# A change to a kernel

A Trainium2 kernel in Tile. Each change is traced through the code before it is run; then its result is given, and at the end why.

## The inputs

From the reference program:

~~~python
D_MODEL = 1024
BATCH = 1
SEQ = 2048
DEPTH = 1
D_MIX = 2 * D_MODEL
D_ATT = D_MIX // 2
ATT_HEAD_DIM = 64
ATT_HEADS = D_ATT // ATT_HEAD_DIM
ATT_STEPS = 128
DILATIONS = (1, 4, 16)
D_SSM = D_MIX - D_ATT
SSM_HEAD_DIM = 64
SSM_HEADS = D_SSM // SSM_HEAD_DIM
SSM_GROUPS = 2
SSM_STATE = 128
CONV_WIDTH = 4
CHUNK = 128
D_CONV = D_SSM + 2 * SSM_GROUPS * SSM_STATE
D_IN_PROJ = 4 * D_ATT + D_SSM + D_CONV + SSM_HEADS
SPLITS = (D_ATT, 2 * D_ATT, 3 * D_ATT, 4 * D_ATT, 4 * D_ATT + D_SSM, 4 * D_ATT + D_SSM + D_CONV)
NORM_EPS = 1e-5
kernel_name = 'hybrid_dilated_attn_ssd_block'
_drawn_inputs = setup_inputs
def setup_inputs(seed: int = 0) -> dict:
    key = jax.random.key(seed)
    ks = jax.random.split(key, 14)
    beta = (8.0 * DEPTH) ** -0.25
    f32 = jnp.float32
    x = jax.random.normal(ks[0], (BATCH, SEQ, D_MODEL), f32)
    col_scale = np.ones((D_IN_PROJ,), np.float32)
    col_scale[2 * D_ATT:3 * D_ATT] = beta
    col_scale[4 * D_ATT + D_SSM:4 * D_ATT + 2 * D_SSM] = beta
    w_in = jax.random.normal(ks[1], (DEPTH, D_MODEL, D_IN_PROJ), f32) * (D_MODEL ** -0.5) * jnp.asarray(col_scale)
    conv_w = jax.random.normal(ks[2], (DEPTH, CONV_WIDTH, D_CONV), f32) * (CONV_WIDTH ** -0.5)
    conv_b = 0.02 * jax.random.normal(ks[3], (DEPTH, D_CONV), f32)
    dt0 = jnp.exp(jax.random.uniform(ks[4], (DEPTH, SSM_HEADS), f32, math.log(1e-3), math.log(1e-1)))
    dt_bias = dt0 + jnp.log(-jnp.expm1(-dt0))
    a_log = jnp.log(jax.random.uniform(ks[5], (DEPTH, SSM_HEADS), f32, 1.0, 16.0))
    d_skip = 1.0 + 0.1 * jax.random.normal(ks[6], (DEPTH, SSM_HEADS), f32)
    att_norm_g = 1.0 + 0.1 * jax.random.normal(ks[7], (DEPTH, D_ATT), f32)
    ssm_norm_g = 1.0 + 0.1 * jax.random.normal(ks[8], (DEPTH, D_SSM), f32)
    w_out = jax.random.normal(ks[9], (DEPTH, D_MIX, D_MODEL), f32) * (D_MIX ** -0.5) * beta
    ln_g = 1.0 + 0.1 * jax.random.normal(ks[10], (DEPTH, D_MODEL), f32)
    ln_b = 0.02 * jax.random.normal(ks[11], (DEPTH, D_MODEL), f32)
    return {'x': x, 'w_in': w_in, 'conv_w': conv_w, 'conv_b': conv_b, 'dt_bias': dt_bias,
            'a_log': a_log, 'd_skip': d_skip, 'att_norm_g': att_norm_g, 'ssm_norm_g': ssm_norm_g,
            'w_out': w_out, 'ln_g': ln_g, 'ln_b': ln_b}
def setup_inputs(seed=0):
    import zlib
    import numpy as np
    out = dict(_drawn_inputs(seed))
    spreads = {}
    factors = {'conv_b': 3.806, 'ln_b': 2.849, 'd_skip': 2.683}
    for name, (base, spread) in spreads.items():
        noise = np.random.default_rng([zlib.crc32(name.encode()), seed]).standard_normal(out[name].shape)
        drawn = base * np.exp(spread * noise) if base else spread * noise
        out[name] = __import__('jax').numpy.asarray(drawn.astype(out[name].dtype))
    for name, factor in factors.items():
        out[name] = (out[name] * factor).astype(out[name].dtype)
    return out
~~~

## The kernel

This version passes the check below. Parts that the changes do not touch are left out, as marked.

~~~python
from contextlib import ExitStack
import numpy as np
import concourse.bass as bass
import concourse.tile as tile
from concourse import mybir
from concourse._compat import with_exitstack
F32 = mybir.dt.float32
F32R = mybir.dt.float32r
AF = mybir.ActivationFunctionType
OP = mybir.AluOpType
PSUM = bass.MemoryType.PSUM
DRAM = bass.MemoryType.DRAM
S = 2048
D = 1024
NR = 16
NJ = 128
# ... lines 17 to 22 left out
def hybrid_layer(ctx, tc, xT, xc, w52, wv, convw, convb, dtb, alog, dskp, gcol, wout,
                 lng, lnb, tabs, cst, out):
    nc = tc.nc
    def dap(t, off, ap):
        return bass.AP(tensor=t.tensor, offset=t.offset + off, ap=ap)
    ORDER = [*range(8, 16), *range(8)]
    consts = ctx.enter_context(tc.tile_pool(name="consts", bufs=1))
    dram = ctx.enter_context(tc.tile_pool(name="scr", bufs=1, space=DRAM))
    def dtile(name, shape):
        return dram.tile(shape, F32, name=name, tag=name)
    d_qh = [dtile(f"d_qh{i}", [128, S]) for i in range(8)]
    d_ql = [dtile(f"d_ql{i}", [128, S]) for i in range(8)]
    d_kh = [dtile(f"d_kh{i}", [128, S]) for i in range(8)]
# ... lines 36 to 41 stand in the diff
    d_T = {(p, n): dtile(f"d_T{p}{n}", [2, 128, 4, 512]) for p in range(2)
           for n in ("B11", "B21", "B22", "T1", "T2", "T3", "T4")}
    d_cu = [dtile(f"d_cu{i}", [128, 2, 512]) for i in range(12)]
    d_bc = [dtile(f"d_bc{g}", [128, 16, 2, 128]) for g in range(2)]
    d_cs = dtile("d_cs", [256, 128])
    d_us = [dtile(f"d_us{g}", [16, 128, 4, 128]) for g in range(2)]
    d_uh = [dtile(f"d_uh{g}", [4, 128, 2, 4, 128]) for g in range(2)]
# ... lines 49 to 57 left out
    gc = consts.tile([128, 16], F32, name="gc")
    def evac(i, o, a):
        if i % 2:
# ... lines 61 to 77 stand in the diff
            xh, xl = [[None, None] for k in range(8)], [[None, None] for k in range(8)]
            for i in range(2):
                for k in range(8):
                    xh[k][i] = xp.tile([128, 1024], F32R, name=f"xh{k}_{i}")
                    xl[k][i] = xp.tile([128, 1024], F32R, name=f"xl{k}_{i}")
            vw = {}
            COLS = ((0, 256), (256, 256), (512, 256), (768, 272))
# ... lines 85 to 91 stand in the diff
                vw[k] = (vh, vl)
            def v_mm(ps, pc, r, k):
                s = slice(r % 8 * NJ, r % 8 * NJ + NJ)
                h, l = xh[k][r // 8][:, s], xl[k][r // 8][:, s]
                ps = ps[:, 0:COLS[pc][1]]
# ... lines 97 to 101 left out
            def v_out(ps, pc, r):
                c0, w = COLS[pc][0], 256
                if pc == 3:
                    nc.vector.tensor_copy(dtj[:, 16 * r:16 * r + 16], ps[:, w:w + 16])
                r4, s4 = r // 4, r % 4
                if s4 == 0:
# ... lines 108 to 119 stand in the diff
                    nc.sync.dma_start(st[:, s], xT[k * 128:(k + 1) * 128, i * 1024:(i + 1) * 1024][:, s])
# ... lines 121 to 152 stand in the diff
                        if pc == 0:
                            load_x(k, i)
                        for r in range(8):
                            v_mm(pst[r], pc, 8 * i + r, k)
                    for r in range(8):
                        v_out(pst[r], pc, 8 * i + r)
                if pc == 0:
                    nc.sync.dma_start(ident, cst[:, 0:128])
                    nc.sync.dma_start(tri, cst[:, 128:256])
                    nc.sync.dma_start(cw, convw)
                    nc.sync.dma_start(cb, convb)
# ... lines 164 to 171 stand in the diff
        tp = c1.enter_context(tc.tile_pool(name="tp", bufs=1, reuse_waits="tile"))
        ev = c1.enter_context(tc.tile_pool(name="ev", bufs=6, reuse_waits="tile"))
        def token_side(p):
            T = []
            def step(nm):
                def f():
                    T.append([tp.tile([128, 4, 512], F32R, name=f"T{nm}{x}") for x in "hl"])
                    for a, t in enumerate(T[-1]):
                        nc.gpsimd.dma_start(t.rearrange("p k t -> p (k t)"),
# ... lines 181 to 212 stand in the diff
                    nc.tensor.matmul(ps, w[:, 0, k], th[:, k], start=start and k == 0, stop=False,
                                     skip_group_check=not start)
                    nc.tensor.matmul(ps, w[:, 0, k], tl[:, k], start=False, stop=False,
# ... lines 216 to 250 stand in the diff
                s = 512 * (2 * p + q)
                nc.sync.dma_start(d_za[i + ci][:, s:s + 512], e)
            return f
        def fin_qk(p, i, scale):
            dh, dl = (d_kh, d_kl) if scale == 1.0 else (d_qh, d_ql)
            def f(ci, q, e):
                hi = ev.tile([128, 512], F32R, name="ev")
                nc.scalar.activation(hi, e, AF.Copy, scale=scale)
                nc.vector.scalar_tensor_tensor(e, e, scale, hi.bitcast(F32), op0=OP.mult, op1=OP.subtract)
                s = slice(512 * (2 * p + q), 512 * (2 * p + q) + 512)
                nc.sync.dma_start(dh[i + ci][:, s], hi.bitcast(F32))
                nc.sync.dma_start(dl[i + ci][:, s], e)
            return f
        def fin_zs(p, i):
            t = cp.tile([128, 16, 2, 8, 8], F32, name="ez", bufs=1)
            def f(ci, q, e):
                nc.scalar.activation(t[:, :, ci, 4 * q:4 * q + 4].rearrange("p n r j -> p r n j"),
                                     e.rearrange("p (r n j) -> p r n j", r=4, j=8), AF.Silu)
                if (ci, q) == (1, 0):
                    nc.sync.dma_start(dap(d_zs[i // 4], 256 * p + i % 4 * 64,
                                          [[512, 128], [128 * 512, 16], [1, 128]]),
                                      t.rearrange("p n c r j -> p n (c r j)"))
            return f
        def fin_u(i):
            def f(ci, q, e):
                nc.sync.dma_start(d_cu[i + ci][:, q], e)
            return f
        def conv_tiles(i):
            U = []
            for ci in range(2):
                u = cp.tile([128, 19, NJ], F32, name="U", bufs=2)
                for tb in range(2):
                    nc.sync.dma_start(u[:, 3 + tb:19:4, :],
                                      d_cu[i + ci][:, tb].rearrange("p (s j) -> p s j", j=NJ))
                nc.sync.dma_start(u[:, 0, 1:NJ], d_cu[i + ci][:, 1, 3 * NJ:4 * NJ - 1])
                nc.gpsimd.memset(u[:, 0:3, 0:1], 0.0)
                U.append(u)
            return U
        def conv_fin(i, U):
# ... lines 290 to 320 stand in the diff
            nc.sync.dma_start(al, alog)
            bb = lambda a: a[:, None, :].to_broadcast([128, 16, 16])
            v3 = lambda a: a.rearrange("p (n h) -> p n h", h=16)
# ... lines 324 to 329 stand in the diff
            nc.scalar.activation(u, u, AF.Exp, scale=-1.0)
            z = dp.tile([128, 16, 16], F32, name="z")
            nc.vector.tensor_scalar(z, u, 2.0, None, op0=OP.add)
            nc.vector.reciprocal(z, z)
            nc.vector.tensor_tensor(z, z, u, op=OP.mult)
            z2 = dp.tile([128, 16, 16], F32, name="z2")
# ... lines 336 to 338 left out
            for m in (13, 11, 9, 7, 5, 3, 1):
                nc.vector.tensor_tensor(h, h, z2, op=OP.mult)
                nc.vector.tensor_scalar(h, h, 2.0 / m, None, op0=OP.add)
            nc.vector.tensor_tensor(h, h, z, op=OP.mult)
            nc.vector.tensor_scalar(xr, xr, 0.0, None, op0=OP.max)
            nc.vector.tensor_tensor(dts, xr, h, op=OP.add)
            nc.scalar.activation(al, al, AF.Exp)
# ... lines 346 to 351 stand in the diff
            nc.tensor.matmul(pc[:, 256:512], ones, a2, start=True, stop=True)
            nc.vector.tensor_copy(cs, v3(pc[:, 0:256]))
# ... lines 354 to 359 stand in the diff
                                    cs.rearrange("p n h -> p (n h)")[:, i * 128:(i + 1) * 128], ident)
# ... lines 361 to 452 stand in the diff
                    nc.sync.dma_start(d_uh[g][n][:, p], v4(t.bitcast(F32)))
        conv, zs = [("c", i) for i in range(0, 12, 2)], [("s", i) for i in range(0, 8, 2)]
        rest = []
        for i in range(0, 8, 2):
            rest += [("q", i), ("k", i), ("z", i)]
        one_ = [x for i in range(4) for x in (conv[i], zs[i])]
        jobs = [(0, x) for x in one_ + conv[4:]]
# ... lines 460 to 520 stand in the diff
        stp = c2.enter_context(tc.tile_pool(name="stp", bufs=2, side="right", reuse_waits="tile"))
        cm_ = c2.enter_context(tc.tile_pool(name="cm", bufs=1, side="right", reuse_waits="tile"))
        psN = c2.enter_context(tc.tile_pool(name="psN", bufs=2, space=PSUM, reuse_waits="tile"))
        io = c2.enter_context(tc.tile_pool(name="io", bufs=1, reuse_waits="tile"))
        psS = c2.enter_context(tc.tile_pool(name="psS", bufs=4, space=PSUM, reuse_waits="tile"))
        psT = c2.enter_context(tc.tile_pool(name="psT", bufs=2, space=PSUM, reuse_waits="tile"))
        f2 = lambda a: a.rearrange("p r j -> p (r j)")
        f4 = lambda a: a.rearrange("p a b j -> p (a b j)")
        def load_pair(pr):
            A = {"pr": pr, "num": [], "tab": {}, "v": {}, "q": {0: []}, "k": []}
            A["st"] = stp.tile([128, 192], F32, name="st")
            return A
        def load_qk(A):
            pr = A["pr"]
            for x, src, to in (("qh", d_qh, A["q"][0]), ("kh", d_kh, A["k"]),
                               ("ql", d_ql, A["q"][0]), ("kl", d_kl, A["k"])):
                t = (io if x[0] == "q" else qk[pr % 2]).tile([128, NR, NJ], F32R, name=x, bufs=1)
                nc.gpsimd.dma_start(f2(t), src[pr])
                to.append(t)
        def load_dil(A, d):
            pr = A["pr"]
            tb = A["tab"][d] = io.tile([128, 2, (128, 256, 256)[d]], F32, name=f"tb{d}", bufs=1)
            c0 = (512, 256, 0)[d]
            nc.sync.dma_start(tb, tabs[2 * pr:2 * pr + 2, :, c0:c0 + tb.shape[2]].rearrange("h p c -> p h c"))
            v = A["v"][d] = io.tile([128, 16, 128], F32, name="v", bufs=3)
            nc.gpsimd.dma_start(v, d_v[d][:, :, pr * 128:pr * 128 + 128].rearrange("b p e -> p b e"))
        def stat(A, k, d, h, blk):
            kh = 2 * k + h
            if d == 0:
                c = kh * 16 + blk
            elif d == 1:
# ... lines 552 to 554 left out
            return A["st"][:, c:c + 1]
# ... lines 556 to 569 left out
        def first(d, qd, b):
            return d == 0 or qd == 0 and (d == 1 or b == 0)
        def scores(A, d, qd, half):
            P = io.tile([128, 2, 2, 256], F32, name="P", bufs=3)
            tab = A["tab"][d]
            sp = [psS.tile([128, 512], F32, name="S") for h in range(2)]
# ... lines 576 to 595 left out
            for h in range(2):
                for b in range(2):
# ... lines 598 to 600 left out
                    c0 = 256 * b
# ... lines 602 to 612 left out
        def transposes(d, qd, half, P):
            pts = {}
            for which in (0, 1):
# ... lines 616 to 618 left out
                tp = psT.tile([128, 2, 2, 128], F32, name="T")
# ... lines 620 to 626 left out
        def values(A, d, qd, half, pts):
            if half == 0:
                if qd == 0:
                    A["num"].append(cm_.tile([128, NR, NJ], F32, name="num", bufs=6))
                A["N"] = psN.tile([128, 512], F32, name="N")
            nm, num, v = A["N"], A["num"][d], A["v"][d]
# ... lines 633 to 651 left out
        def statistics(A, part):
            pr, st, dst = A["pr"], A["st"], d_st[A["pr"]]
# ... lines 654 to 670 left out
        def weights(A, part):
            m_, s_ = A["cm"][:, :, 0], A["cm"][:, :, 1]
            if part == 0:
                mm = A["mm"] = cm_.tile([128, 32], F32, name="mm")
# ... lines 675 to 679 left out
            mm = A["mm"]
# ... lines 681 to 686 left out
        def combine(A, d):
            pr = A["pr"]
            last = pr == 7
# ... lines 690 to 692 left out
            acc = A.get("acc")
            if d < 3:
# ... lines 695 to 699 left out
                if d == 2 and last:
                    for i in range(4):
                        u7.append(io.tile([128, 2, 2, 128], F32, name="PT", bufs=4).rearrange("p a b t -> p (a b) t"))
# ... lines 703 to 718 left out
        W, SP, u7, free, os_ = {}, {}, [], [], []
        def big(name, dt=F32R):
            pool, n = ring[name]
            return f2(pool.tile([128, NR, NJ], dt, name=name.split("_")[0], bufs=n))
# ... lines 723 to 743 left out
        def split(n, br, cs=slice(0, 8)):
# ... lines 745 to 760 left out
        raw, sr = {}, {}
# ... lines 762 to 820 left out
        TA = 2
        E = mybir.EngineType
        with tc.manual_schedule(engines={E.PE, E.DVE, E.Activation, E.Pool}):
# ... lines 824 to 879 left out
            small = stp.tile([128, 192], F32, name="st")
# ... lines 881 to 931 left out
        steps = qpos[:, None] - kpos[None, :]
# ... lines 933 to 951 left out
    A = {}
# ... lines 953 to 970 left out
def kernel(**inputs):
# ... lines 972 to 975 left out
    args = [nc.dram_tensor(n, a.shape, mybir.dt.from_np(a.dtype), kind="ExternalInput").ap()
            for n, a in arrays.items()]
    args.append(nc.dram_tensor("out_0_dram", (S, D), F32, kind="ExternalOutput").ap())
# ... lines 979 to 983 left out
~~~

## The check

Each version is built for the chip and then run in the instruction-level simulator with its race detector on. The run must end, and the outputs must be finite and agree with the reference within bounds. A version can fail by a data race, a semaphore race, a deadlock, NaN or inf, wrong values, a read of memory that it has not written, or a refusal by the build. The simulator fills memory that was never written with NaN and refuses most reads of bytes that still belong to an earlier tile. Tile gives a tile its slot at its first write; tiles of one tag take their slots in the order in which the code first writes them, while other ready work may be reordered; a deadlock over slots is found when the kernel is built.

## Change 1, to the kernel above

~~~diff
--- before.py
+++ after.py
@@ -36,6 +36,7 @@
     d_kl = [dtile(f"d_kl{i}", [128, S]) for i in range(8)]
     d_za = [dtile(f"d_za{i}", [128, S]) for i in range(8)]
     d_v = [dtile(f"d_v{d}", [16, 128, D]) for d in range(3)]
+    d_wc = dtile("d_wc", [12, 7, 128, 1024])
     d_dt = dtile("d_dt", [128, 16, 16])
     d_xs = [dtile(f"d_xs{g}", [16, 128, 4, 128]) for g in range(2)]
     d_zs = [dtile(f"d_zs{g}", [16, 128, 2, 4, 64]) for g in range(2)]
@@ -61,17 +62,30 @@
             nc.vector.tensor_copy(o, a)
         else:
             nc.scalar.copy(o, a)
-    LEFT = ("B11", "B21", "T2", "T1", "T3", "B22", "T4")
+    LEFT = ("B11", "T1", "B21", "T2", "B22", "T4", "T3")
     with ExitStack() as c1:
         sm = c1.enter_context(tc.tile_pool(name="sm", bufs=1))
-        pp = c1.enter_context(tc.tile_pool(name="pp", bufs=4, space=PSUM))
-        ss = c1.enter_context(tc.tile_pool(name="ss", bufs=4, space=PSUM))
+        pp = c1.enter_context(tc.tile_pool(name="pp", bufs=5, space=PSUM))
+        ss = c1.enter_context(tc.tile_pool(name="ss", bufs=3, space=PSUM))
         tri = sm.tile([128, 128], F32, name="tri")
-        ones = sm.tile([128, 128], F32, name="ones")
-        nc.gpsimd.memset(ones, 1.0)
         cw = sm.tile([128, 12, 4], F32, name="cw")
         cb = sm.tile([128, 12], F32, name="cb")
         dsk = sm.tile([128, 8], F32, name="dsk")
+        def sums_load(pool, p, k):
+            r = [pool.tile([128, 1024], F32, name="st", bufs=4 if p == 0 else 2) for _ in range(2)]
+            for h in range(2):
+                kk = k + 4 * h
+                nc.sync.dma_start(r[h], xT[kk * 128:(kk + 1) * 128, p * 1024:(p + 1) * 1024])
+            return r
+        def sums_part(pool, p, k, r, c):
+            b11, b12, b21, b22 = r[0][:, 0:512], r[0][:, 512:1024], r[1][:, 0:512], r[1][:, 512:1024]
+            nm, o, a, b = (("T1", b11, b12, b11), ("T3", b12, b22, b12), ("T2", b22, b22, b11),
+                           ("T4", b21, b22, b21))[c]
+            nc.vector.tensor_tensor(o, a, b, op=OP.subtract)
+            t = pool.tile([128, 2, 512], F32R, name="to", bufs=6 if p == 0 else 1)
+            nc.scalar.copy(t[:, 0], o)
+            nc.vector.tensor_tensor(t[:, 1], o, t[:, 0].bitcast(F32), op=OP.subtract)
+            nc.sync.dma_start(dap(d_T[p, nm], k * 512, [[2048, 128], [128 * 2048, 2], [1, 512]]), t.bitcast(F32))
         with tc.tile_pool(name="ts", bufs=1, reuse_waits="tile") as ts, \
                 tc.tile_pool(name="xp", bufs=1, reuse_waits="tile") as xp, \
                 tc.tile_pool(name="vp", bufs=1, side="right", reuse_waits="tile") as vp:
@@ -85,7 +99,7 @@
             def load_v(pc, k):
                 c0, w = COLS[pc]
                 vh, vl = [vp.tile([128, 272], F32R, name=f"v{p}{k}")[:, 0:w] for p in "hl"]
-                raw = vp.tile([128, 272], F32, name="vraw", bufs=2)[:, 0:w]
+                raw = vp.tile([128, 272], F32, name="vraw", bufs=5)[:, 0:w]
                 nc.sync.dma_start(raw, wv[:, k, c0:c0 + w])
                 nc.scalar.copy(vh, raw)
                 nc.gpsimd.tensor_tensor(vl, raw, vh.bitcast(F32), op=OP.subtract)
@@ -108,12 +122,8 @@
                     vts[0] = vp.tile([128, 4, 256], F32, name="vt", bufs=2)
                 vt = vts[0]
                 evac(r, vt[:, s4, :], ps[:, 0:w])
-                nc.sync.dma_start(dap(d_v[2], r * 8 * D + c0, [[128 * D, 16], [D, 8], [1, w]]), vt[:, s4, :])
                 if s4 == 3:
                     nc.sync.dma_start(dap(d_v[0], r4 * 4 * 128 * D + c0, [[D, 128], [128 * D, 4], [1, w]]), vt)
-                    for n in range(4):
-                        nc.sync.dma_start(dap(d_v[1], (4 * n + r4) * 128 * D + c0, [[D, 32], [32 * D, 4], [1, w]]),
-                                          vt[32 * n:32 * n + 32])
             def load_x(k, i):
                 st = ts.tile([128, 1024], F32, name="st", bufs=4)
                 for s in [slice(0, 512), slice(512, 1024)] if k == i == 0 else [slice(0, 1024)]:
@@ -121,32 +131,15 @@
                     nc.scalar.copy(xh[k][i][:, s], st[:, s])
                     nc.vector.tensor_tensor(xl[k][i][:, s], st[:, s], xh[k][i].bitcast(F32)[:, s],
                                             op=OP.subtract)
-            def sums(p, k):
-                r = [ts.tile([128, 1024], F32, name="st", bufs=4) for _ in range(2)]
-                for h in range(2):
-                    kk = k + 4 * h
-                    nc.sync.dma_start(r[h], xT[kk * 128:(kk + 1) * 128, p * 1024:(p + 1) * 1024])
-                b11, b12, b21, b22 = r[0][:, 0:512], r[0][:, 512:1024], r[1][:, 0:512], r[1][:, 512:1024]
-                sub = lambda o, a, b: nc.vector.tensor_tensor(o, a, b, op=OP.subtract)
-                sub(b11, b12, b11)
-                sub(b12, b22, b12)
-                sub(b22, b22, b11)
-                sub(b21, b22, b21)
-                for t, names in zip(r, (("T1", "T3"), ("T4", "T2"))):
-                    h = ts.tile([128, 1024], F32R, name="tp", bufs=6)
-                    l = ts.tile([128, 1024], F32R, name="tp", bufs=6)
-                    nc.scalar.copy(h, t)
-                    nc.vector.tensor_tensor(l, t, h.bitcast(F32), op=OP.subtract)
-                    for a, x in enumerate((h, l)):
-                        for c, nm in enumerate(names):
-                            nc.sync.dma_start(d_T[p, nm][a][:, k], x.bitcast(F32)[:, 512 * c:512 * c + 512])
-                for nm, kk, s in (("B11", k, 0), ("B21", k + 4, 0), ("B22", k + 4, 512)):
-                    for a, x in enumerate((xh, xl)):
-                        nc.sync.dma_start(d_T[p, nm][a][:, k], x[kk][p].bitcast(F32)[:, s:s + 512])
+            def quarters(p):
+                for k in range(4):
+                    for nm, kk, s in (("B11", k, 0), ("B21", k + 4, 0), ("B22", k + 4, 512)):
+                        for a, x in enumerate((xh, xl)):
+                            nc.sync.dma_start(d_T[p, nm][a][:, k], x[kk][p].bitcast(F32)[:, s:s + 512])
             for pc in range(4):
                 for i in range(2):
-                    pst = [pp.tile([128, 512], F32, name="pp") for _ in range(4)]
-                    pst += [ss.tile([128, 512], F32, name="ss") for _ in range(4)]
+                    pst = [pp.tile([128, 512], F32, name="pp") for _ in range(5)]
+                    pst += [ss.tile([128, 512], F32, name="ss") for _ in range(3)]
                     for k in range(8):
                         if i == 0:
                             load_v(pc, k)
@@ -164,8 +157,12 @@
                     nc.sync.dma_start(dsk, dskp)
                     nc.sync.dma_start(gc, gcol)
                 if pc < 2:
-                    for k in range(4):
-                        sums(pc, k)
+                    for k in (2 * pc, 2 * pc + 1):
+                        r = sums_load(ts, 0, k)
+                        for c in range(4):
+                            sums_part(ts, 0, k, r, c)
+                if pc in (1, 2):
+                    quarters(pc - 1)
             nc.sync.dma_start(d_dt.rearrange("j r h -> j (r h)"), dtj)
         wp = c1.enter_context(tc.tile_pool(name="wp", bufs=7, reuse_waits="tile"))
         wr = c1.enter_context(tc.tile_pool(name="wr", bufs=7, reuse_waits="tile"))
@@ -181,32 +178,49 @@
                                             d_T[p, nm][a].rearrange("p k t -> p (k t)"))
                 return f
             return T, [step(nm) for nm in LEFT]
-        def column_side(ct0, ct1):
-            W, q = [], []
-            for ct in (ct0, ct1):
-                for h in range(2):
-                    t = wr.tile([128, 4, 128], F32, name="wr")
-                    nc.sync.dma_start(t, w52[ct][:, 4 * h:4 * h + 4, :])
-                    q.append(t)
-            a11, a12, a21, a22 = q
-            s1 = wr.tile([128, 4, 128], F32, name="wr")
-            tt = lambda o, a, b, op=OP.subtract: nc.vector.tensor_tensor(o, a, b, op=op)
-            def two(src):
+        def column_load(ct0, ct1):
+            q = {nm: wr.tile([128, 4, 128], F32, name="wr") for nm in ("S1", "A11", "A12", "A22", "A21")}
+            for nm, ct, h in (("A21", ct1, 0), ("A22", ct1, 1), ("A11", ct0, 0), ("A12", ct0, 1)):
+                nc.sync.dma_start(q[nm], w52[ct][:, 4 * h:4 * h + 4, :])
+            return q
+        def column_side(q, save=None):
+            W = []
+            tt = lambda o, a, b, op=OP.subtract: nc.vector.tensor_tensor(q[o], q[a], q[b], op=op)
+            def two(nm):
                 t = wp.tile([128, 2, 4, 128], F32R, name="w")
-                nc.scalar.copy(t[:, 0], src)
-                nc.gpsimd.tensor_tensor(t[:, 1], src, t[:, 0].bitcast(F32), op=OP.subtract)
+                nc.scalar.copy(t[:, 0], q[nm])
+                nc.gpsimd.tensor_tensor(t[:, 1], q[nm], t[:, 0].bitcast(F32), op=OP.subtract)
+                if save is not None:
+                    nc.sync.dma_start(d_wc[save, len(W)], t.bitcast(F32).rearrange("p a k c -> p (a k c)"))
                 W.append(t)
             def first():
-                tt(s1, a21, a22, OP.add)
-                tt(a21, a11, a21)
-                two(a11)
+                tt("S1", "A21", "A22", OP.add)
+                two("A11")
+                tt("A21", "A11", "A21")
             def second():
-                two(a12)
-                tt(a11, s1, a11)
-                tt(a12, a12, a11)
-            return W, [first, second] + [lambda t=t: two(t) for t in (a11, s1, a21, a12, a22)]
-        def products(W, T, fin, after, to=None):
-            after = list(after)
+                two("S1")
+            def third():
+                tt("A11", "S1", "A11")
+                two("A12")
+            def fourth():
+                two("A11")
+                tt("A12", "A12", "A11")
+            return W, [first, second, third, fourth] + [lambda nm=nm: two(nm) for nm in ("A12", "A22", "A21")]
+        def column_reload(u):
+            W = []
+            def two():
+                t = wp.tile([128, 2, 4, 128], F32R, name="w")
+                nc.gpsimd.dma_start(t.rearrange("p a k c -> p (a k c)"), d_wc[u, len(W)])
+                W.append(t)
+            return W, [two] * 7
+        later, count = {}, [0]
+        def after(n, f):
+            later.setdefault(count[0] + n, []).append(f)
+        def flush():
+            while later.get(count[0]):
+                later[count[0]].pop(0)()
+            count[0] += 1
+        def products(W, T, fin, to=None):
             def mm(ps, i, start=True):
                 w, (th, tl) = W[i], T[i]
                 for k in range(4):
@@ -216,35 +230,40 @@
                                      skip_group_check=not start)
                     nc.tensor.matmul(ps, w[:, 1, k], th[:, k], start=False, stop=(k == 3),
                                      skip_group_check=not start)
-                for f in after[i]:
-                    f()
             def keep(ps):
                 e = ev.tile([128, 512], F32, name="ev")
                 nc.scalar.copy(e, ps)
                 return e
-            def put(ci, q, a, b, e, op=OP.add):
+            def put(ci, q, a, e, op=OP.add):
                 if to:
                     v = lambda x: x.rearrange("p (s j) -> p s j", j=NJ)
-                    nc.vector.tensor_tensor(to(ci, q), v(a), v(b), op=op)
+                    nc.vector.tensor_tensor(to(ci, q), v(a), v(e), op=op)
                 else:
-                    nc.vector.tensor_tensor(e, a, b, op=op)
-                fin(ci, q, e)
-            pa, pb, pc, pd = [pp.tile([128, 512], F32, name="pp") for _ in range(4)]
+                    nc.vector.tensor_tensor(e, a, e, op=op)
+                after(1, lambda: fin(ci, q, e))
+            pa, pd, pc, pb = [pp.tile([128, 512], F32, name="pp") for _ in range(4)]
             mm(pa, 0)
             p1 = keep(pa)
-            mm(pb, 1)
-            put(0, 0, p1, pb, p1)
-            mm(pa, 2, False)
+            flush()
+            mm(pc, 1)
+            p5 = keep(pc)
+            flush()
+            mm(pb, 2)
+            put(0, 0, pb, p1)
+            flush()
+            mm(pa, 3, False)
             u2 = keep(pa)
-            mm(pc, 3)
-            p5 = keep(pc)
-            mm(pa, 4, False)
-            u3 = keep(pa)
-            put(1, 1, u3, p5, p5)
-            mm(pc, 5, False)
-            put(0, 1, u2, pc, u2)
-            mm(pd, 6)
-            put(1, 0, u3, pd, u3, OP.subtract)
+            flush()
+            mm(pc, 4, False)
+            put(0, 1, pc, u2)
+            flush()
+            mm(pd, 5)
+            p4 = keep(pd)
+            flush()
+            mm(pa, 6, False)
+            put(1, 1, pa, p5)
+            put(1, 0, pa, p4, OP.subtract)
+            flush()
         def fin_z(p, i):
             def f(ci, q, e):
                 nc.scalar.activation(e, e, AF.Silu)
@@ -290,31 +309,38 @@
             def f(ci, q, e):
                 nc.vector.tensor_copy(U[ci][:, 1 + q, 1:NJ], U[ci][:, 17 + q, 0:NJ - 1])
                 if (ci, q) in ((1, 0), (0, 1)):
-                    conv_out(U[ci], i + ci)
+                    for n, g in enumerate(conv_steps(U[ci], i + ci)):
+                        after(n + 3 * ci, g)
             return f
-        def conv_out(U, i):
-            acc = cp.tile([128, NR, NJ], F32, name="acc", bufs=1)
-            nc.vector.tensor_scalar(acc, U[:, 0:16, :], cw[:, i, 0:1], None, op0=OP.mult)
-            for j in range(1, 4):
-                nc.vector.scalar_tensor_tensor(acc, U[:, j:j + 16, :], cw[:, i, j:j + 1], acc,
-                                               op0=OP.mult, op1=OP.add)
-            o = U[:, 0:16, :].rearrange("p s j -> p (s j)").rearrange("p (n r j) -> p n r j", r=NR, j=8)
-            for b in range(4):
-                nc.scalar.activation(o.rearrange("p n (b s) j -> p b s n j", b=4)[:, b],
-                                     acc.rearrange("p (s b) (n j) -> p b s n j", b=4, j=8)[:, b],
-                                     AF.Silu, bias=cb[:, i:i + 1])
-            o2 = o.rearrange("p n r j -> p n (r j)")
-            if i < 8:
-                t = d_xs[i // 4]
-                nc.sync.dma_start(dap(t, (i % 4) * 128, [[512, 128], [128 * 512, 16], [1, 128]]), o2)
-            else:
-                t = d_bc[i % 2]
-                nc.sync.dma_start(dap(t, ((i - 8) // 2) * 128, [[4096, 128], [256, 16], [1, 128]]), o2)
+        def conv_steps(U, i):
+            acc = []
+            def first():
+                acc.append(cp.tile([128, NR, NJ], F32, name="acc", bufs=1))
+                nc.scalar.activation(acc[0], U[:, 0:16, :], AF.Copy, scale=cw[:, i, 0:1])
+            def tap(j):
+                return lambda: nc.vector.scalar_tensor_tensor(acc[0], U[:, j:j + 16, :], cw[:, i, j:j + 1], acc[0],
+                                                              op0=OP.mult, op1=OP.add)
+            def last():
+                o = U[:, 0:16, :].rearrange("p s j -> p (s j)").rearrange("p (n r j) -> p n r j", r=NR, j=8)
+                for b in range(4):
+                    nc.scalar.activation(o.rearrange("p n (b s) j -> p b s n j", b=4)[:, b],
+                                         acc[0].rearrange("p (s b) (n j) -> p b s n j", b=4, j=8)[:, b],
+                                         AF.Silu, bias=cb[:, i:i + 1])
+                o2 = o.rearrange("p n r j -> p n (r j)")
+                if i < 8:
+                    t = d_xs[i // 4]
+                    nc.sync.dma_start(dap(t, (i % 4) * 128, [[512, 128], [128 * 512, 16], [1, 128]]), o2)
+                else:
+                    t = d_bc[i % 2]
+                    nc.sync.dma_start(dap(t, ((i - 8) // 2) * 128, [[4096, 128], [256, 16], [1, 128]]), o2)
+            return [first, tap(1), tap(2), tap(3), last]
         dts = sm.tile([128, 16, 16], F32, name="dts")
         cs = sm.tile([128, 16, 16], F32, name="cs")
         een = sm.tile([128, 16, 16], F32, name="een")
         dec = sm.tile([128, 16, 16], F32, name="dec")
         def decays(dp):
+            ones = dp.tile([128, 128], F32, name="ones")
+            nc.gpsimd.memset(ones, 1.0)
             dtbt = dp.tile([128, 16], F32, name="dtbt")
             nc.sync.dma_start(dtbt, dtb)
             al = dp.tile([128, 16], F32, name="al")
@@ -324,6 +350,7 @@
             xr = dp.tile([128, 16, 16], F32, name="xr")
             for r in range(NR):
                 nc.sync.dma_start(xr[8 * r:8 * r + 8], dap(d_dt, r * 16, [[256, 8], [2048, 16], [1, 16]]))
+            yield
             nc.vector.tensor_tensor(xr, xr, bb(dtbt), op=OP.add)
             u = dp.tile([128, 16, 16], F32, name="u")
             nc.scalar.activation(u, xr, AF.Abs)
@@ -346,6 +373,7 @@
             nc.vector.tensor_scalar(al, al, -1.0, None, op0=OP.mult)
             adt = dp.tile([128, 16, 16], F32, name="adt")
             nc.vector.tensor_tensor(adt, dts, bb(al), op=OP.mult)
+            yield
             pc = ss.tile([128, 512], F32, name="ss")
             a2 = adt.rearrange("p n h -> p (n h)")
             nc.tensor.matmul(pc[:, 0:256], tri, a2, start=True, stop=True)
@@ -354,6 +382,7 @@
             nc.vector.tensor_tensor(een, v3(pc[:, 256:512]), cs, op=OP.subtract)
             nc.scalar.activation(een, een, AF.Exp)
             nc.scalar.activation(dec, v3(pc[:, 256:512]), AF.Exp)
+            yield
             pt2 = ss.tile([128, 512], F32, name="ss")
             for i in range(2):
                 nc.tensor.transpose(pt2[:, i * 128:(i + 1) * 128],
@@ -361,92 +390,110 @@
             cst2 = dp.tile([128, 2, 128], F32, name="cst2")
             nc.vector.tensor_copy(cst2, pt2[:, 0:256].rearrange("p (i l) -> p i l", l=128))
             nc.sync.dma_start(dap(d_cs, 0, [[128, 128], [128 * 128, 2], [1, 128]]), cst2)
-        def split_w(e):
+        def split_w(e, hf):
             g = gc[:, e:e + 1]
-            for hf in range(2):
-                s = slice(hf * 512, hf * 512 + 512)
-                raw = cp.tile([128, 512], F32, name="woraw", bufs=2)
-                nc.sync.dma_start(raw, wout[e * 128:(e + 1) * 128, s])
+            s = slice(hf * 512, hf * 512 + 512)
+            raw = cp.tile([128, 512], F32, name="woraw", bufs=2)
+            nc.sync.dma_start(raw, wout[e * 128:(e + 1) * 128, s])
+            def f():
                 t = cp.tile([128, 2, 512], F32R, name="wot", bufs=2)
                 nc.scalar.activation(t[:, 0], raw, AF.Copy, scale=g)
                 nc.vector.scalar_tensor_tensor(t[:, 1], raw, g, t[:, 0].bitcast(F32), op0=OP.mult,
                                                op1=OP.subtract)
                 nc.sync.dma_start(d_wo[e][:, :, s], t.bitcast(F32))
-        def ssd(n, g):
-            xs = sd.tile([128, 4, 128], F32, name="xs", bufs=2)
+            after(2, f)
+        def copy_v(d, b):
+            o = (b % 4 * 512 + b // 4 * 32, 8 * b)[d - 1]
+            nc.sync.dma_start(d_v[d][b], dap(d_v[0], o * D, [[128 * D, (4, 16)[d - 1]], [D, (32, 8)[d - 1]], [1, D]]))
+        b64 = lambda a, n, g: a[:, n, 8 * g:8 * g + 8][:, :, None].to_broadcast([128, 8, 64])
+        h64 = lambda a: a.rearrange("p (h e) -> p h e", e=64)
+        v4 = lambda a: a.rearrange("p (c l) -> p c l", l=128)
+        def ssd_load(n, g):
+            A = dict(n=n, g=g)
+            A["csb"] = csb = sd.tile([128, 8, 128], F32, name="csb", bufs=1)
+            A["xs"] = xs = sd.tile([128, 4, 128], F32, name="xs", bufs=2)
             nc.sync.dma_start(xs, d_xs[g][n])
-            bc = sd.tile([128, 2, 128], F32, name="bc", bufs=2)
+            A["bc"] = bc = sd.tile([128, 2, 128], F32, name="bc", bufs=2)
             nc.sync.dma_start(bc, d_bc[g][:, n])
-            csb = sd.tile([128, 8, 128], F32, name="csb", bufs=1)
             nc.sync.dma_start(csb, dap(d_cs, (n * 16 + g * 8) * 128, [[0, 128], [128, 8], [1, 128]]))
-            zt = sd.tile([128, 2, 4, 64], F32, name="zt", bufs=1)
-            nc.sync.dma_start(zt, d_zs[g][n])
-            hs = slice(8 * g, 8 * g + 8)
-            b64 = lambda a: a[:, n, hs][:, :, None].to_broadcast([128, 8, 64])
-            h64 = lambda a: a.rearrange("p (h e) -> p h e", e=64)
+            return A
+        def ssd1(A):
+            n, g, xs, bc, csb = [A[k] for k in ("n", "g", "xs", "bc", "csb")]
             px = ss.tile([128, 512], F32, name="ss")
             for c in range(4):
                 nc.tensor.transpose(px[:, c * 128:(c + 1) * 128], xs[:, c, :], ident)
-            xdt = sd.tile([128, 512], F32, name="xdt")
-            nc.vector.tensor_tensor(h64(xdt), h64(px), b64(dts), op=OP.mult)
-            pb = ss.tile([128, 512], F32, name="ss")
+            A["xdt"] = xdt = sd.tile([128, 512], F32, name="xdt")
+            nc.vector.tensor_tensor(h64(xdt), h64(px), b64(dts, n, g), op=OP.mult)
+            A["pb"] = pb = ss.tile([128, 512], F32, name="ss")
             nc.tensor.transpose(pb[:, 0:128], bc[:, 0, :], ident)
             nc.tensor.matmul(pb[:, 128:256], bc[:, 0, :], bc[:, 1, :], start=True, stop=True)
-            cbm = sd.tile([128, 128], F32, name="cbm")
-            nc.vector.tensor_tensor(cbm, pb[:, 128:256], tri, op=OP.mult)
+            nc.vector.tensor_tensor(pb[:, 256:384], pb[:, 128:256], tri, op=OP.mult)
             if n < 15:
-                bs = [sd.tile([128, 128], F32R, name=f"bs{p}") for p in "hl"]
+                A["bs"] = bs = [sd.tile([128, 128], F32R, name=f"bs{p}", bufs=2) for p in "hl"]
                 nc.scalar.copy(bs[0], pb[:, 0:128])
                 nc.vector.tensor_tensor(bs[1], pb[:, 0:128], bs[0].bitcast(F32), op=OP.subtract)
-                xde = sd.tile([128, 512], F32, name="xde")
-                nc.gpsimd.tensor_tensor(h64(xde), h64(xdt), b64(een), op=OP.mult)
-                xds = [sd.tile([128, 512], F32R, name=f"xde{p}") for p in "hl"]
-                nc.scalar.copy(xds[0], xde)
-                nc.gpsimd.tensor_tensor(xds[1], xde, xds[0].bitcast(F32), op=OP.subtract)
-            e2 = sd.tile([128, 4, 128], F32, name="e2")
+                A["xde"] = xde = sd.tile([128, 512], F32, name="xde")
+                nc.gpsimd.tensor_tensor(h64(xde), h64(xdt), b64(een, n, g), op=OP.mult)
+            A["mt"] = mt = sd.tile([128, 8, 128], F32, name="mt")
+            for h in range(8):
+                nc.scalar.activation(mt[:, h, :], csb[:, h, :], AF.Relu, scale=-1.0,
+                                     bias=cs[:, n, 8 * g + h:8 * g + h + 1])
+        def ssd2(A):
+            n, g, csb, mt, pb = [A[k] for k in ("n", "g", "csb", "mt", "pb")]
+            nc.scalar.activation(mt, mt, AF.Exp, scale=-1.0)
+            nc.vector.tensor_tensor(mt, mt, pb[:, 256:384][:, None, :].to_broadcast([128, 8, 128]), op=OP.mult)
+            if n < 15:
+                A["xds"] = xds = [sd.tile([128, 512], F32R, name=f"xde{p}") for p in "hl"]
+                nc.scalar.copy(xds[0], A["xde"])
+                nc.gpsimd.tensor_tensor(xds[1], A["xde"], xds[0].bitcast(F32), op=OP.subtract)
             if n:
+                A["e2"] = e2 = sd.tile([128, 4, 128], F32, name="e2")
                 ce = csb.rearrange("p (q a) l -> p q a l", a=2)
                 for a in range(2):
                     nc.scalar.activation(e2[64 * a:64 * a + 64], ce[64 * a:64 * a + 64, :, a, :], AF.Exp)
-            mt = sd.tile([128, 8, 128], F32, name="mt", bufs=1)
-            for h in range(8):
-                nc.vector.tensor_scalar(mt[:, h, :], csb[:, h, :], cs[:, n, 8 * g + h:8 * g + h + 1],
-                                        0.0, op0=OP.subtract, op1=OP.min)
-            nc.scalar.activation(mt, mt, AF.Exp)
-            nc.vector.tensor_tensor(mt, mt, cbm[:, None, :].to_broadcast([128, 8, 128]), op=OP.mult)
+        def ssd3(A):
+            g = A["g"]
+            A["xd"] = xd = sd.tile([128, 4, 128], F32, name="xd")
+            for c in range(4):
+                nc.scalar.activation(xd[:, c], A["xs"][:, c], AF.Copy, scale=dsk[:, 4 * g + c:4 * g + c + 1])
+            A["zt"] = zt = sd.tile([128, 2, 4, 64], F32, name="zt", bufs=1)
+            nc.sync.dma_start(zt, d_zs[g][A["n"]])
+        def ssd4(A):
+            n, g, xdt, mt, xd = [A[k] for k in ("n", "g", "xdt", "mt", "xd")]
+            if n:
+                po = ss.tile([128, 512], F32, name="ss")
+                for c in range(4):
+                    nc.tensor.matmul(po[:, c * 128:(c + 1) * 128], H[g][:, c * 128:(c + 1) * 128],
+                                     A["bc"][:, 1, :], start=True, stop=True)
+                y = sd.tile([128, 4, 128], F32, name="y")
+                nc.vector.tensor_tensor(y, v4(po), A["e2"], op=OP.mult)
+                if n < 15:
+                    nc.gpsimd.tensor_tensor(h64(H[g]), h64(H[g]), b64(dec, n, g), op=OP.mult)
             pd = ss.tile([128, 512], F32, name="ss")
             for h in range(8):
                 a = h % 2
                 nc.tensor.matmul(pd[64 * a:64 * a + 64, (h // 2) * 128:(h // 2) * 128 + 128],
                                  xdt[:, h * 64:h * 64 + 64], mt[:, h, :], start=True, stop=True)
-            y = sd.tile([128, 4, 128], F32, name="y")
-            v4 = lambda a: a.rearrange("p (c l) -> p c l", l=128)
-            xd = sd.tile([128, 4, 128], F32, name="xd")
-            nc.gpsimd.tensor_tensor(xd, xs, dsk[:, 4 * g:4 * g + 4][:, :, None].to_broadcast([128, 4, 128]),
-                                    op=OP.mult)
+            nc.vector.tensor_tensor(xd, v4(pd), xd, op=OP.add)
             if n:
-                po = ss.tile([128, 512], F32, name="ss")
-                for c in range(4):
-                    nc.tensor.matmul(po[:, c * 128:(c + 1) * 128], H[g][:, c * 128:(c + 1) * 128],
-                                     bc[:, 1, :], start=True, stop=True)
-                nc.vector.tensor_tensor(y, v4(po), e2, op=OP.mult)
                 nc.gpsimd.tensor_tensor(xd, xd, y, op=OP.add)
-            nc.vector.tensor_tensor(y, v4(pd), xd, op=OP.add)
-            yz = y.rearrange("p c (h l) -> p c h l", h=2)
-            nc.gpsimd.tensor_tensor(yz, yz, zt.rearrange("p h c l -> p c h l"), op=OP.mult)
-            nc.sync.dma_start(d_us[g][n], y)
+        def ssd5(A):
+            n, g, xd, zt = [A[k] for k in ("n", "g", "xd", "zt")]
             if n < 15:
+                bs, xds = A["bs"], A["xds"]
                 pst = ss.tile([128, 512], F32, name="ss")
                 for i, (a, b) in enumerate(((0, 0), (0, 1), (1, 0))):
                     nc.tensor.matmul(pst, bs[a], xds[b], start=(i == 0), stop=(i == 2))
                 if n:
-                    nc.gpsimd.tensor_tensor(h64(H[g]), h64(H[g]), b64(dec), op=OP.mult)
                     nc.vector.tensor_tensor(H[g], H[g], pst, op=OP.add)
                 else:
                     nc.vector.tensor_copy(H[g], pst)
+            yz = xd.rearrange("p c (h l) -> p c h l", h=2)
+            nc.vector.tensor_tensor(yz, yz, zt.rearrange("p h c l -> p c h l"), op=OP.mult)
+            nc.sync.dma_start(d_us[g][n], xd)
             if n < 4:
                 yh, yl = [sd.tile([128, 512], F32R, name=f"xde{p}") for p in "hl"]
-                y1 = y.rearrange("p c l -> p (c l)")
+                y1 = xd.rearrange("p c l -> p (c l)")
                 nc.scalar.copy(yh, y1)
                 nc.vector.tensor_tensor(yl, y1, yh.bitcast(F32), op=OP.subtract)
                 for p, t in enumerate((yh, yl)):
@@ -460,61 +507,99 @@
         jobs += [(1, x) for x in one_ + [conv[4], rest[0], conv[5]] + rest[1:]]
         jobs += [(2, x) for x in rest]
         base = {"c": 40, "s": 32, "q": 0, "k": 8, "z": 24}
+        cts = [(base[k] + i, base[k] + i + 1) for _, (k, i) in jobs]
         T, steps = token_side(0)
-        W, prep = column_side(*[base[jobs[0][1][0]] + jobs[0][1][1] + i for i in range(2)])
-        for f in prep[:3]:
+        q = column_load(*cts[0])
+        W, prep = column_side(q)
+        for f in prep[:4]:
             f()
         for f in steps:
             f()
-        for f in prep[3:]:
+        for f in prep[4:]:
             f()
+        q = column_load(*cts[1])
         units = [(n, g) for n in range(16) for g in range(2)]
-        done = 0
+        spots = [7 * 22 + 2 + (5 * i if i < 14 else 70 + (17 * (i - 14)) // 4) for i in range(32)]
+        SSD, global_q, sd, H = {}, [None], None, None
+        def ssd_plan():
+            nonlocal sd, H
+            cps.close()
+            sd = c1.enter_context(tc.tile_pool(name="sd", bufs=1, side="right", reuse_waits="tile"))
+            H = [sd.tile([128, 512], F32, name=f"H{g}") for g in range(2)]
+            def load(i):
+                SSD[i] = ssd_load(*units[i])
+            for i, at in enumerate(spots):
+                n0 = at - count[0]
+                after(max(0, n0 - 2 if i else 0), lambda i=i: load(i))
+                for d, f in ((0, ssd1), (1, ssd2), (2, ssd3), (3, ssd4), (4, ssd5)):
+                    after(n0 + d + (i == 0), lambda i=i, f=f: f(SSD[i]))
         cps = ExitStack()
         cp = cps.enter_context(tc.tile_pool(name="cpa", bufs=1, side="right", reuse_waits="tile"))
-        decays(cp)
-        for m, (ph, (kind, i)) in enumerate(jobs):
-            p = ph % 2
-            hooks = [[] for _ in range(7)]
-            nT, nW = T, None
-            if m + 1 < len(jobs):
-                ph2, (kind2, i2) = jobs[m + 1]
-                nW, prep = column_side(base[kind2] + i2, base[kind2] + i2 + 1)
-                for j in range(7):
-                    hooks[j].append(prep[j])
-                if ph2 != ph:
-                    nT, steps = token_side(ph2 % 2)
+        E = mybir.EngineType
+        with tc.manual_schedule(engines={E.PE, E.DVE, E.Activation, E.Pool}):
+            sub = ExitStack()
+            dps = decays(sub.enter_context(tc.tile_pool(name="dtp", bufs=1, side="right", reuse_waits="tile")))
+            next(dps)
+            for j in range(32):
+                later.setdefault(2 * j + 1, []).append(lambda j=j: split_w(j // 2, j % 2))
+            for j in range(32):
+                later.setdefault(2 * j + 2, []).append(lambda j=j: copy_v(1 + j // 16, j % 16))
+            raws = {}
+            for m, (ph, (kind, i)) in enumerate(jobs):
+                p = ph % 2
+                nT = T
+                if m + 1 < len(jobs):
+                    ph2 = jobs[m + 1][0]
+                    if ph2 == 2:
+                        nW, prep = column_reload(m + 1 - 32)
+                    else:
+                        u = [x for _, x in jobs[32:]].index(jobs[m + 1][1]) if jobs[m + 1][1] in rest else None
+                        nW, prep = column_side(q, u)
                     for j in range(7):
-                        hooks[j].append(steps[j])
-            to = None
-            if kind == "c" and p == 0:
-                fin = fin_u(i)
-            elif kind == "c":
-                U = conv_tiles(i)
-                to = lambda ci, q: U[ci][:, 5 + q:19:4, :]
-                fin = conv_fin(i, U)
-            elif kind == "s":
-                fin = fin_zs(p, i)
-            elif kind == "z":
-                fin = fin_z(p, i)
-            else:
-                fin = fin_qk(p, i, -0.125 if kind == "q" else 1.0)
-            products(W, T, fin, hooks, to)
-            W, T = nW, nT
-            if ph == 0:
-                for e in range(2 * m, min(16, 2 * m + 2)):
-                    split_w(e)
-            if m in (9, 20):
-                cps.close()
-            if m == 9:
-                cp = cps.enter_context(tc.tile_pool(name="cpb", bufs=1, side="right", reuse_waits="tile"))
-            if m == 20:
-                sd = c1.enter_context(tc.tile_pool(name="sd", bufs=1, side="right", reuse_waits="tile"))
-                H = [sd.tile([128, 512], F32, name=f"H{g}") for g in range(2)]
-            upto = max(0, min(32, (m - 20) * 32 // 21))
-            while done < upto:
-                ssd(*units[done])
-                done += 1
+                        after(j, prep[j])
+                    if ph2 != ph:
+                        nT, steps = token_side(ph2 % 2)
+                        for j in range(7):
+                            after(j, steps[j])
+                if m + 2 < len(jobs) and jobs[m + 2][0] < 2:
+                    def load(m=m):
+                        global_q[0] = column_load(*cts[m + 2])
+                    after(6, load)
+                to = None
+                if kind == "c" and p == 0:
+                    fin = fin_u(i)
+                elif kind == "c":
+                    U = []
+                    after(0, lambda i=i, U=U: U.extend(conv_tiles(i)))
+                    to = lambda ci, q, U=U: U[ci][:, 5 + q:19:4, :]
+                    fin = conv_fin(i, U)
+                elif kind == "s":
+                    fin = fin_zs(p, i)
+                elif kind == "z":
+                    fin = fin_z(p, i)
+                else:
+                    fin = fin_qk(p, i, -0.125 if kind == "q" else 1.0)
+                if m == 22:
+                    after(0, ssd_plan)
+                if 5 <= m < 9:
+                    for c in range(4):
+                        after(1 + c, lambda c=c, k=m - 5: sums_part(sums, 1, k, raws[k], c))
+                    if m < 8:
+                        after(6, lambda k=m - 4: raws.__setitem__(k, sums_load(sums, 1, k)))
+                products(W, T, fin, to)
+                W, T, q = nW, nT, global_q[0]
+                if m in (1, 2, 3):
+                    next(dps, None)
+                if m == 4:
+                    sub.close()
+                    sums = sub.enter_context(tc.tile_pool(name="sums", bufs=1, side="right", reuse_waits="tile"))
+                    raws[0] = sums_load(sums, 1, 0)
+                if m == 9:
+                    sub.close()
+                    cps.close()
+                    cp = cps.enter_context(tc.tile_pool(name="cpb", bufs=1, side="right", reuse_waits="tile"))
+            while any(later.values()):
+                flush()
     with ExitStack() as c2:
         qk = [c2.enter_context(tc.tile_pool(name=f"qk{i}", bufs=1, side="right", reuse_waits="tile"))
               for i in range(2)]
~~~

### Trace

**1. Hunks in order.**
- `d_wc` is a new DRAM tile, [12, 7, 128, 1024].
- `LEFT` is reordered. `pp` goes from 4 to 5 banks and `ss` from 4 to 3. `ones` leaves `sm`. `sums` splits into `sums_load`/`sums_part`.
- `vraw` goes from 2 to 5 buffers. The `d_v[1]` and `d_v[2]` stores disappear and `copy_v` replaces them.
- `column_load`, `column_side` and `column_reload` replace the old column code. `products` is reordered, with a queue `later`/`after`/`flush`.
- keep
- The main loop runs under `manual_schedule`, with new pools `dtp` and `sums`.

**2. Do weights and tokens still pair?** `column_side` appends A11, S1, A12, A11 (now S1−A11), A12 (now A12 minus that), A22, A21 (now A11−A21). `first` splits A11 before any overwrite, and `third` overwrites A11 only after that split. `LEFT` gives B11, T1, B21, T2, B22, T4, T3.
- Bank pa holds P1, then +P6 (`u2`), then +P7.
- Bank pc holds P5, then +P3.
- Outputs: (0,0)=pb+p1, (0,1)=pc+u2, (1,1)=pa+p5, (1,0)=pa−p4.

These are the Winograd sums. pa and pc are own banks, so no other `start` clears their bits between the groups.

**3. `sums_part` in place.** c=0 puts b12−b11 in b11 (T1). c=1 puts b22−b12 in b12 (T3). c=2 puts b22−T1 in b22 (T2). c=3 puts T2−b21 in b21 (T4). Each reads its sources before their overwrite. The store pattern, k*512 with `[2048,128],[128*2048,2],[1,512]`, is exactly [2,128,4,512] at k. For p=0, k=0,1 run at pc=0 and 2,3 at pc=1. For p=1, jobs m=5..8 give k=0..3. `quarters(0)` and `quarters(1)` supply the B tiles. Token set 1 is first fetched in m=9, after all of these.

**4. `copy_v`.** The removed store put r, j=8n+jj at `d_v[2][n]` row 8r+jj. The copy for d=2, b=n reads rows 128r+8b+jj in order (r, jj), which is the same. For d=1, b=4n+r4, the source is 512·r4+128·s4+32n+jj, landing at row 32·s4+jj, as the old store had it. The 32 copies sit in slots 2..64, all before attention.

**5. The queue.** Each `products` has seven `flush` calls, so job m covers slots 7m..7m+6. `while later.get(count[0])` also runs entries appended to the current slot. W'[j] and T'[j] are written in slot j, after `mm` of j was issued, so 7 `wp` buffers and single T buffers suffice. Column loads at `after(6)` follow `prep[6]` in the list, so the readers of the old five `wr` tiles are already in program order. `global_q[0]` after job m is for m+2, which job m+1 prepares.

**6. Saved weights.** There are 10+22+12 = 44 jobs. Each of the 12 `rest` entries occurs in phase 1 and is saved at its index `u`. Phase 2 reloads `m + 1 - 32`, which is 0 at m=31 and 11 at m=42. `len(W)` is taken before the append on both sides. The cast to F32R goes through gpsimd, which the Trainium skill requires of a casting DMA.

**7. Could the `ev` buffers deadlock?** In a q/k job the first writes run p1, p5, u2, hi, p4, hi, next p1, hi, hi. When `fin(1,1)` asks for its `hi`, p5, p4 and the next p1 are held. The other three slots belong to tiles whose last reads are already in the code. A strictly circular choice would ask for p5's own slot there. The scheduler allocates from a free pool instead, so three of six held leaves room.

**8. Convolution.** U is made in slot 0 and `put(0,0)` writes it in slot 2. The fins run (0,0), (0,1), (1,1), (1,0), so each trigger has both q done. ci=0 steps fall at job slots 5..9 and ci=1 at 10..14, so one `acc` serves. The last conv job, m=20, ends at slot 154. That entry was queued at 147, ahead of `ssd_plan`, which is queued into the same slot at m=22, so `cps.close()` follows it. `fin_zs` still stores at (1,0), the last fin.

**9. Other pool lifetimes.** `split_w` ends at slot 65, before the m=9 close. At slot 2j+3, raw j+1 loads before f(j), so two `woraw` are live with two buffers. `decays` takes its four segments at the start and at m=1,2,3, and closes at m=4. `ones` is used inside it alone as far as printed.

**10. SSD trips.** Unit 0 loads at slot 154 and runs 157..161. Unit 1 loads at 159 and runs 161..165. `csb` of unit 0 ends in `ssd1` at 157. With spacing 4 (units 14 and 15), load(15) is at +2 while `csb` ended at +1. `ssd5(14)` precedes `ssd1(15)` in their common slot, having been queued first. Unit 31 starts at 298 and ends at 302, below 308. `ss` holds pb across slots with px, po, pd, pst in turn; three buffers suffice. H is read for `po`, then scaled, then `pst` is added, in that order. n=15 skips bs/xds consistently.

**11. SSD arithmetic.** Relu of cs−csb followed by Exp with scale −1 equals exp(min(csb−cs, 0)). `pb[:, 256:384]` is an fp32 PSUM output with one PSUM input, which is legal. GpSimd touches only SBUF tiles. `xd` is dsk·xs, +pd, +y, times zt: unchanged.

**12. Space.** Long-lived `tp` 114688, `wp` 28672, `wr` 14336, `ev` 12288 and `sm` 4896, with visible consts about 576, make 175456. `sd` is now 36864 (bs +1024, cbm −512) while `sm` lost 512: 212320 both before and after, so the passing version had the same sum. The first block gains 3264−512, giving about 209568 visible, below the 212320 that already fits. PSUM is 5+3 = 8 banks. Some const lines are left out, but they count equally in both versions.

**13. Weighing.** No fault was met. The riskiest new access is `fin(1,1)` and `fin(1,0)` taking `ev` tiles one slot after the next product's `keep`; the six buffers in `bufs=6` close it, given allocation from a free pool. Next is the reuse of cpb space by `sd`, closed by the queue order in slot 154. The forecast is a pass, with a slot deadlock as the leading residual.

Verdict before the run: it passes the check (chance of passing: 82 in 100).

### Result

The version passed the check. It also gave the right result on a Trainium2 chip.

## Why change 1 passed

A near version deadlocked:

~~~text
DeadlockException: Deadlock detected!
Tile U_4526 (needed by I-4527, InstDMACopy from kernel.py::302) is waiting for a slot of tag 'U' (without tag= or offset=, a tile's tag is its name) of pool 'cpb' (bufs=2); all of that tag's slots are held by U_4219, U_4224.
Tile acc_4397 (needed by I-4398, InstActivation from kernel.py::319) is waiting for a slot of tag 'acc' (without tag= or offset=, a tile's tag is its name) of pool 'cpb' (bufs=1); all of that tag's slots are held by acc_4341.
[cut]
~~~

From that version to this one (the hunks that bear on the fault; 8 others are left out):

~~~diff
--- before.py
+++ after.py
@@ -311,5 +311,5 @@
                 if (ci, q) in ((1, 0), (0, 1)):
                     for n, g in enumerate(conv_steps(U[ci], i + ci)):
-                        after(n, g)
+                        after(n + 3 * ci, g)
             return f
         def conv_steps(U, i):
@@ -561,5 +570,6 @@
                     fin = fin_u(i)
                 elif kind == "c":
-                    U = conv_tiles(i)
+                    U = []
+                    after(0, lambda i=i, U=U: U.extend(conv_tiles(i)))
                     to = lambda ci, q, U=U: U[ci][:, 5 + q:19:4, :]
                     fin = conv_fin(i, U)
~~~

The place most likely to break was the convolution's single `acc` buffer (`bufs=1`). In a phase 1 conv job, the ci=0 trigger `fin(0,1)` runs in job slot 5, and its five steps fill slots 5 to 9. The ci=1 trigger `fin(1,0)` runs in slot 7.

The near version queued with `after(n, g)`, so ci=1's `first` ran at slot 7 while ci=0's `tap(3)` and `last` were still to come. Under `manual_schedule` the Activation order is fixed. That `first` wanted the only slot of `acc`, and ci=0's `last`, also on Activation, came behind it.

The message fits: `acc_4397`, needed by the InstActivation I-4398, waits for `acc_4341`. `U_4526` waits for `U_4219` and `U_4224`, likely because the stalled convolution never finishes reading them.

`after(n + 3 * ci, g)` moves ci=1 to slots 10 to 14, past the last use of the first `acc`. Slot 14 is slot 0 of the next job but one, which is the next conv job except after the last one, m=20. There `after(0, lambda i=i, U=U: U.extend(conv_tiles(i)))` queues the new U tiles behind the old `last`, which a direct call at job setup would precede. Whether that direct call alone would deadlock was not run.

The deciding rule, one slot per `bufs` and release only after a tile's last access, fits the message and the code.

The trace in hindsight. The forecast was right. Step 8 decided it: "ci=0 steps fall at job slots 5..9 and ci=1 at 10..14, so one `acc` serves", which recounts correctly and is the very line that the near version lacked. One phrase of step 13 is false: `fin(1,1)` and `fin(1,0)` take their `ev` tiles in the same slot as the next product's first `keep`, right behind it, not one slot after it; step 7 has that order right. Step 13 ranked the `ev` buffers as the riskiest access; the near run shows that `acc` was the tighter one. Step 7 leaned on allocation from a free pool; the result settles its doubt, since the build found no slot cycle. The slot counts of steps 8 and 10 recount to the same values.

To carry over. When work is spread over queue slots under a fixed engine order, write out each trigger's slots and check that a tag's last reader precedes the next first write beyond its `bufs`. Where spreading work reaches a later job, check that job's allocations as well.
